# Transformer layer with latent attention, pooling, memory attention and convolutional feed-forward

A Trainium2 kernel in raw Bass, and a series of changes to it. Each change is traced through the code, then its result is given.

The kernel runs one layer as a stream of weight units: ScalarE rounds each raw weight block into `whi`, VectorE writes the remainder into `wlo`, and TensorE multiplies with both parts; the split runs at most four units ahead of it. TensorE fills PSUM banks with projections, transposes and attention scores; ScalarE evacuates most of them and applies the activation functions; VectorE does the splits, norms, rotations, softmax steps and convolutions. Pool builds the constants and masks, then multiplies the pooled branch in `bufY` by the gates in `gp_sb`, and applies the post-norm gains. Buffers such as `ropet`, `cu`, `gp_sb` and the banks `at` and `sc` are reused from trip to trip. Counting semaphores with computed thresholds order every producer and consumer, since each engine runs its own instruction stream.

## The inputs

The reference program's inputs, by name, type and shape:

~~~text
x: float32 [1, 256, 2048]
mem: float32 [1, 256, 2048]
positions: int32 [1, 256]
g_mix_pre: float32 [1, 2048]
w_in: float32 [1, 2048, 6208]
g_q_a: float32 [1, 512]
w_q_b: float32 [1, 512, 3072]
g_kv_a: float32 [1, 512]
w_kv_b: float32 [1, 512, 4096]
w_attn_br: float32 [1, 2048, 2048]
w_pool_grp: float32 [1, 4, 256, 256]
pool_scale: float32 [1, 1024]
w_pool_br: float32 [1, 1024, 2048]
w_mix_out: float32 [1, 2048, 2048]
g_mix_post: float32 [1, 2048]
g_mem_pre: float32 [1, 2048]
g_mem_kv: float32 [1, 2048]
w_mem_q: float32 [1, 2048, 2048]
w_mem_kv: float32 [1, 2048, 4096]
w_mem_o: float32 [1, 2048, 2048]
g_mem_post: float32 [1, 2048]
g_ffn_pre: float32 [1, 2048]
w_ffn_in: float32 [1, 2048, 11264]
conv_w: float32 [1, 3, 11264]
conv_b: float32 [1, 11264]
w_ffn_out: float32 [1, 5632, 2048]
g_ffn_post: float32 [1, 2048]
~~~

## The kernel

This version passes the check below. Parts that the changes do not touch are left out, as marked.

~~~python
from contextlib import ExitStack
import numpy as np
import concourse.bass as bass
from concourse import mybir
ALU = mybir.AluOpType
ACT = mybir.ActivationFunctionType
AX = mybir.AxisListType
F32 = mybir.dt.float32
F32R = mybir.dt.float32r
I32 = mybir.dt.int32
P = 128
NEG = -1.0e30
THETA = 10000.0
EPS = 1e-6
WINDOWS = (2, 4, 8, 16)
RAW_SLOTS = 4
AHEAD = 4
TWO_PI_A = 6.28125
TWO_PI_B = 0.0019350051879882812
TWO_PI_C = float(2 * np.pi - TWO_PI_A - TWO_PI_B)
ROUND = 12582912.0
def hybrid_layer(nc, a, out, x3_spill):
    S, D = a["x"].shape[1:]
    TT = S // P
    KD = D // P
    QL = a["w_q_b"].shape[1]
    KL = QL // P
    NH = 16
    NOPE, ROPE, VD = 128, 64, 128
    HALF = ROPE // 2
    PW = a["w_pool_br"].shape[1]
    KP = PW // P
    DFF = a["w_ffn_out"].shape[1]
    KF = DFF // P
    NC = 512
    ND = D // NC
    NF = DFF // NC
    QPAIR = 2 * (NOPE + ROPE)
    SCALE = float((NOPE + ROPE) ** -0.5)
    MHD = D // 4
    MSCALE = float(MHD ** -0.5)
    V_LAT = 0
    V_POOLIN = V_LAT + 2 * KD // 2
    V_KPE = V_POOLIN + 2 * KD // 2
    V_GRP = V_KPE + 4
    V_YP = V_GRP + 4
    V_ATT = V_YP + ND * KP // 2
    V_YA = V_ATT + NH // 2 * 12
    V_MIX = V_YA + ND * 8
    V_MKV = V_MIX + ND * 8
    V_MQ = V_MKV + 2 * ND * 8
    V_MO = V_MQ + ND * 8
    V_FIN = V_MO + ND * 8
    V_FOUT = V_FIN + 2 * NF * 8
    N_UNITS = V_FOUT + ND * 24
    U_LAT, U_POOLIN, U_KPE, U_YP, U_ATT = 0, 2, 4, 5, 9
    U_YA = U_ATT + 3 * NH // 2
    U_MIX = U_YA + ND
    U_MKV = U_MIX + ND
    U_MQ = U_MKV + 2 * ND
    U_MO = U_MQ + ND
    U_FIN = U_MO + ND
    U_FOUT = U_FIN + 2 * NF
    T_X, T_Q, T_C, T_D, T_Y, T_O = 0, 8, 10, 12, 16, 20
    T_MRG = T_O + NH // 2
    T_MEM = T_MRG + 8
    T_X2 = T_MEM + 8
    T_MOUT = T_X2 + 8
    T_X3 = T_MOUT + 8
    A_SET, A_KPE, A_PAIR = 0, 2, 3
    A_MK = A_PAIR + 5 * NH // 2
    A_MQ = A_MK + 2 * ND
    N_X, N_Q, N_C, N_MEM, N_Y1, N_X2, N_Y2, N_X3, N_Y3 = range(9)
    G_MIX, G_MEM, G_MEMKV, G_FFN = 0, KD, 2 * KD, 3 * KD
    G_Q, G_KV, G_POOL = 4 * KD, 4 * KD + KL, 4 * KD + 2 * KL
    NG = 4 * KD + 2 * KL + KP
    def rows(name):
        return a[name][0].rearrange("(k p) n -> p k n", p=P)
    w_in, w_qb, w_kvb = rows("w_in"), rows("w_q_b"), rows("w_kv_b")
    w_grp = a["w_pool_grp"][0].rearrange("g (c p) d -> p (g c) d", p=P)
    C_Q, C_C, C_PE, C_U = 0, QL, 2 * QL, 2 * QL + ROPE
    C_GA, C_GP = C_U + PW, C_U + PW + D
# ... lines 83 to 86 left out
    def sb(scope, name, shape, dt=F32):
        return scope.enter_context(nc.sbuf_tensor(name, shape, dt))
    def sem(name):
        return ctx.enter_context(nc.semaphore(name))
# ... lines 91 to 169 left out
    bank = [ctx.enter_context(nc.psum_tensor(f"bank{i}", [P, 512], F32)) for i in range(8)]
# ... lines 171 to 200 left out
    def filled(f):
        return f + 1 if isinstance(f, int) and f < T_Y else f + 1 - 4
    def f32(ap):
        return ap.bitcast(F32)
    SQ = {}
# ... lines 206 to 231 left out
        def column(c, w, col, n=NC, kd=KD):
            for j in range(kd // 4):
                load(c + j, j, w[:, 4 * j:4 * j + 4, bass.ds(col, n)], n)
# ... lines 235 to 274 left out
    def _(pool):
        pool.memset(ident[:, :], 0.0).then_inc(pm_step, 1)
        pool.wait_ge(pm_step, 1)
        pool.affine_select(out=ident[:, :], in_=ident[:, :], compare_op=ALU.not_equal, fill=1.0, base=0,
                           pattern=[[-1, P]], channel_multiplier=1).then_inc(ident_ok, 1)
        freq = np.float32(THETA) ** (-np.arange(0, ROPE, 2, dtype=np.float32) / np.float32(ROPE))
        for j in range(HALF):
            last = pool.memset(invf[:, j:j + 1], float(freq[j]))
        last.then_inc(consts_ok, 1)
        for g, w in enumerate(WINDOWS):
            pool.memset(pm1[:, g, :], 1.0 / w)
            last = pool.memset(pm0[:, g, w - 1:S], 1.0 / w)
            for t in range(w - 1):
                last = pool.memset(pm0[:, g, t:t + 1], 1.0 / (t + 1))
        last.then_inc(pm_step, 1)
        pool.wait_ge(pm_step, 2)
        n = 2
        for g, w in enumerate(WINDOWS):
            for pm, width in ((pm0, S), (pm1, P)):
                pool.affine_select(out=pm[:, g, :], in_=pm[:, g, :], compare_op=ALU.is_ge, fill=0.0, base=0,
                                   pattern=[[1, width]], channel_multiplier=-1).then_inc(pm_step, 1)
                n += 1
                pool.wait_ge(pm_step, n)
                pool.affine_select(out=pm[:, g, :], in_=pm[:, g, :], compare_op=ALU.is_ge, fill=0.0, base=w - 1,
                                   pattern=[[-1, width]], channel_multiplier=1).then_inc(pm_step, 1)
                n += 1
                pool.wait_ge(pm_step, n)
                pool.tensor_tensor(pm[:, g, 0:P], pm[:, g, 0:P], ident[:, :], ALU.subtract).then_inc(pm_ok, 1)
        pool.memset(mask[:, :], 0.0).then_inc(mp_ok, 1)
        pool.wait_ge(mp_ok, 1)
        for b in (0, 2):
            last = pool.affine_select(out=mask[:, b * P:(b + 1) * P], in_=mask[:, b * P:(b + 1) * P],
                                      compare_op=ALU.is_ge, fill=NEG, base=0, pattern=[[-1, P]],
                                      channel_multiplier=1)
            last.then_inc(consts_ok, 1)
        with pool.Fori(0, ND) as i:
            for t in range(TT):
                pool.wait_ge(acc_out[t], U_ATT + 6 * i + 6)
                ya = bufY[:, t, bass.ds(i * NC, NC)]
                pool.tensor_tensor(ya, ya, gp_sb[:, t, :], ALU.mult).then_inc(mp_ok, 1)
        def post(n, y, gain, k):
            pool.wait_ge(gpost_in, 16 * (k + 1))
            for j in range(ND):
                for t in range(TT):
                    pool.wait_ge(sq_done, SQ[n] + 2 * j + t + 1)
                    ya = y[:, t, j * NC:(j + 1) * NC]
                    pool.tensor_tensor(ya, ya, gain[:, j * NC:(j + 1) * NC], ALU.mult).then_inc(y_gained, 1)
        post(N_Y1, bufY, gpost, 0)
        with pool.Fori(0, ND) as i:
            pool.wait_ge(acc_out[0], U_MQ + 1 + i)
            pool.wait_ge(acc_out[1], U_MQ + 1 + i)
            pool.tensor_copy(mv_sb, memv[:, :, bass.ds(i * NC, NC)]).then_inc(mv_ok, 1)
        post(N_Y2, bufY, gpost, 1)
        post(N_Y3, y3, gpost3, 2)
    @block.tensor
    def _(pe):
        def unit(v, vs, lhs, kts, n, u, first, last):
            s = vs % AHEAD
            pe.wait_ge(lo_done, v + 1)
            for t in range(TT):
                if first and not (isinstance(u, int) and u == 0):
                    pe.wait_ge(acc_out[t], u)
                for kk, k in enumerate(kts):
                    hi, lo = lhs(0, k)[:, t * P:(t + 1) * P], lhs(1, k)[:, t * P:(t + 1) * P]
                    wh, wl = whi[:, s, kk * n:(kk + 1) * n], wlo[:, s, kk * n:(kk + 1) * n]
                    f, l = first and kk == 0, last and kk == len(kts) - 1
                    pe.matmul(acc[t][:, 0:n], hi, wh, start=f, stop=False)
                    pe.matmul(acc[t][:, 0:n], hi, wl, start=False, stop=False)
                    mm = pe.matmul(acc[t][:, 0:n], lo, wh, start=False, stop=l)
                if last and t == 0:
                    mm.then_inc(acc0_ready, 1)
            mm.then_inc(w_used, 1)
        def lhsA(part_, k):
            return actA[:, part_, k, :]
        def lhsB(part_, k):
            return actB[:, part_, k, :]
        def t_wait(f):
            if not (isinstance(f, int) and f < 2):
                pe.wait_ge(t_out, f - 1)
        def t_fill(f, fs, src, k):
            t_wait(f)
            for j in range(2):
                for t in range(TT):
                    o = j * S + t * P
                    mm = pe.transpose(tr[fs % 2][:, o:o + P], src[:, t, (k + j) * P:(k + j + 1) * P], ident[:, :])
            mm.then_inc(t_filled, 1)
        def at_wait(f):
            if not (isinstance(f, int) and f < 2):
                pe.wait_ge(at_out, f - 1)
        pe.wait_ge(ident_ok, 1)
        pe.wait_ge(g_in, 16 * 7)
        pe.transpose(at[0][:, 0:NG], grow[:, :], ident[0:NG, 0:NG]).then_inc(at_filled, 1)
        pe.wait_ge(x_in[0], 16)
        t_fill(T_X, 0, bufX, 0)
# ... lines 369 to 412 left out
        for g in range(4):
# ... lines 414 to 426 left out
            mm.then_inc(w_used, 1)
        pe.wait_ge(rope_ok, 1)
        for t in range(TT):
            mm = pe.transpose(at[A_KPE % 2][0:ROPE, t * P:(t + 1) * P], kpe[:, t, :], ident[:, :])
# ... lines 431 to 437 left out
        with pe.Fori(0, NH // 4) as i:
            for m in range(2):
                v, u, f = V_ATT + 24 * i + 12 * m, U_ATT + 6 * i + 3 * m, A_PAIR + 10 * i + 5 * m
                pair, fs = 2 * i + m, A_PAIR + 5 * m
                for k in range(12):
# ... lines 443 to 449 left out
                    if k in (5, 6):
# ... lines 451 to 454 left out
                        if k == 6:
                            pe.wait_ge(rope_ok, pair + 2)
                            at_wait(f + 2)
                        for t in range(TT):
# ... lines 459 to 479 left out
                    if k in (9, 10):
                        h = k - 9
                        pe.wait_ge(s_norm, 4 * pair + 2 * h + 2)
                        at_wait(f + 3 + h)
                        for b in range(3):
# ... lines 485 to 487 left out
                    if k == 11:
                        pe.wait_ge(at_out, f + 5)
                        t_wait(T_O + pair)
                        for h in range(2):
                            vcol = slice((2 * h + 1) * P, (2 * h + 2) * P)
# ... lines 493 to 498 left out
        def column(v, u, lhs, job):
            for k in range(8):
                unit(v + k, k, lhs, (2 * k, 2 * k + 1), NC, u, k == 0, k == 7)
                job(k)
        def nothing(k):
            pass
        def merged(n):
            def job(k):
                if k in (1, 2):
                    pe.wait_ge(mrg_ok, 2 * n + 2)
                    t_fill(T_MRG + 2 * n + k - 1, k - 1, kch, 2 * (k - 1))
            return job
        def lhs_o(h, k):
            return actB[:, h, k, :]
# ... lines 513 to 529 left out
        def mem_job(k):
            if k == 0:
                pe.wait_ge(mem_in, 16)
            t_fill(T_MEM + k, k, memv, 2 * k)
# ... lines 534 to 553 left out
        def x2_job(k):
            pe.wait_ge(res_done, 8)
            t_fill(T_X2 + k, k, bufX, 2 * k)
            mk_job(ND - 1)(k)
# ... lines 558 to 560 left out
        def mem_head(n):
            def job(k):
                if k == 0:
                    for t in range(TT):
                        pe.wait_ge(acc_out[t], U_MQ + n + 1)
                    for b in range(2):
                        at_wait(A_MQ + 2 * n + b)
                        for j in range(2):
                            for t in range(TT):
                                mm = pe.transpose(at[(A_MQ + b) % 2][:, j * S + t * P:j * S + (t + 1) * P],
                                                  mq_sb[:, t, (2 * b + j) * P:(2 * b + j + 1) * P], ident[:, :])
                        mm.then_inc(at_filled, 1)
                if k == 2:
                    pe.wait_ge(at_out, A_MQ + 2 * n + 2)
                    for t in range(TT):
                        for d in range(4):
                            mm = pe.matmul(sc[0][:, t * S:(t + 1) * S], mqT[:, d, t * P:(t + 1) * P],
                                           memk[:, 4 * n + d, :], start=(d == 0), stop=(d == 3))
                    mm.then_inc(m_filled, 1)
                if k == 4:
                    pe.wait_ge(m_norm, 2 * n + 2)
                    for b in range(2):
                        for t in range(TT):
                            mm = pe.transpose(sc[1][:, b * S + t * P:b * S + (t + 1) * P],
                                              mp_sb[:, t, b * P:(b + 1) * P], ident[:, :])
                    mm.then_inc(mpT_filled, 1)
                if k in (5, 6):
                    pe.wait_ge(mpT_out, n + 1)
                    pe.wait_ge(mv_ok, n + 1)
                    t_wait(T_MOUT + 2 * n + k - 5)
                    for j in range(2):
                        d = 2 * (k - 5) + j
                        for b in range(2):
                            mm = pe.matmul(tr[(k - 5) % 2][:, j * S:(j + 1) * S], mv_sb[:, b, d * P:(d + 1) * P],
                                           mpT[:, b, :], start=(b == 0), stop=(b == 1))
                    mm.then_inc(t_filled, 1)
            return job
        pe.wait_ge(t_out, T_X2 + 8)
        column(V_MQ, U_MQ, lhsA, nothing)
# ... lines 600 to 602 left out
        for k in range(8):
            if k == 6:
                mem_head(ND - 1)(6)
                pe.wait_ge(t_out, T_MOUT + 8)
            unit(V_MO + k, k, lhs_o, (2 * k, 2 * k + 1), NC, U_MO, k == 0, k == 7)
            if k != 6:
                mem_head(ND - 1)(k)
        with pe.Fori(1, ND) as n:
            column(V_MO + 8 * n, U_MO + n, lhs_o, nothing)
        def a_fill(m, i, banks, done):
            for t in range(TT):
                pe.wait_ge(acc_out[t], U_FIN + 2 * i + m + 1)
            if m == 1 or not isinstance(i, int) or i > 0:
                pe.wait_ge(gconv, 4 * i + 4 * m)
            for b in range(2):
                for j in range(2):
                    for t in range(TT):
                        mm = pe.transpose(banks[b][:, j * S + t * P:j * S + (t + 1) * P],
                                          a_sb[:, m, t, (2 * b + j) * P:(2 * b + j + 1) * P], ident[:, :])
                mm.then_inc(done, 1)
        def ffn_turn(i, first):
            for k in range(16):
                if first and k < 8:
                    if k < 6:
                        if k % 2 == 0:
                            pe.wait_ge(res_done, 8 + k + 4)
                        t_fill(T_X3 + k + 2, k, bufX, 2 * (k + 2))
                    pe.wait_ge(t_out, T_X3 + k + 1)
                unit(V_FIN + 16 * i + k, k, lhsA, (2 * (k % 8), 2 * (k % 8) + 1), NC, U_FIN + 2 * i + k // 8,
                     k % 8 == 0, k % 8 == 7)
                if k == 1 and not first:
                    a_fill(1, i - 1, at, ua_filled)
                if k == 9:
                    a_fill(0, i, sc, ga_filled)
        pe.wait_ge(res_done, 8 + 2)
        t_fill(T_X3, 0, bufX, 0)
        t_fill(T_X3 + 1, 1, bufX, 2)
        ffn_turn(0, True)
        with pe.Fori(1, NF) as i:
            ffn_turn(i, False)
        def lhsG(h, k):
            return gT[:, h, k, :]
        def fout(n, first):
            k0 = 0
            for k in range(24):
                kc = (2, 2, 2, 2, 2, 1)[k % 6]
                if first and k0 <= 4 * (NF - 1) < k0 + kc:
                    pe.wait_ge(f_lo, 4 * NF)
                unit(V_FOUT + 24 * n + k, k, lhsG, range(k0, k0 + kc), NC, U_FOUT + n, k == 0, k == 23)
                k0 += kc
                if first and k == 1:
                    a_fill(1, NF - 1, at, ua_filled)
        pe.wait_ge(f_lo, 4 * NF - 4)
        fout(0, True)
        with pe.Fori(1, ND) as n:
            fout(n, False)
    @block.scalar
    def _(act):
        def hi(v, vs):
            if isinstance(v, int) and v >= N_UNITS:
                return
            c = (vs // 2) % RAW_SLOTS
            turn = v // 8 if isinstance(v, int) else None
            act.wait_ge(w_loaded[c], 32 * (turn + 1))
            if v >= AHEAD:
                act.wait_ge(w_used, v - AHEAD + 1)
            act.activation(whi[:, vs % AHEAD, :], raw[:, c, vs % 2, :], ACT.Copy).then_inc(hi_done, 1)
        def hi_at(base, i, per, k):
            ks = base + k + AHEAD
            c = (ks // 2) % RAW_SLOTS
            if isinstance(i, int):
                v = ks + per * i
                if v < N_UNITS:
                    hi(v, v)
                return
            act.wait_ge(w_loaded[c], 32 * (ks // 8 + 1) + i * (4 * per))
            act.wait_ge(w_used, base + k + 1 + i * per)
            act.activation(whi[:, ks % AHEAD, :], raw[:, c, ks % 2, :], ACT.Copy).then_inc(hi_done, 1)
        def evac(u, v, dst, n=None, width=NC, func=ACT.Copy):
            if n is not None:
                act.wait_ge(rstd_done, n + 1)
            for t in range(TT):
                if t == 0:
                    act.wait_ge(acc0_ready, u + 1)
                else:
                    act.wait_ge(w_used, v + 1)
                scale = 1.0 if n is None else rstd[:, n, t:t + 1]
                act.activation(dst[t], acc[t][:, 0:width], func, scale=scale).then_inc(acc_out[t], 1)
        def square(n, k, src, dst=None):
# ... lines 692 to 694 left out
            act.activation(sc[0][:, :], src, ACT.Square,
                           accum_out=part[:, n, t, j:j + 1] if dst is None else dst).then_inc(sq_done, 1)
        def root(n):
            act.wait_ge(var_done, n + 1)
            act.activation(std[:, n, :], var[:, n, :], ACT.Sqrt).then_inc(std_done, 1)
        def t_split(f, fs, dst, scale=None, ready=None):
            if ready is None:
                act.wait_ge(t_filled, filled(f))
            else:
                act.wait_ge(w_used, ready)
            for j in range(2):
                act.activation(dst[j], tr[fs % 2][:, j * S:(j + 1) * S], ACT.Copy,
                               scale=1.0 if scale is None else gcol[:, scale + j:scale + j + 1]).then_inc(t_hi, 1)
        def at_copy(f, fs, dst, width=512, parts=P):
            act.wait_ge(at_filled, f + 1)
            act.activation(dst, at[fs % 2][0:parts, 0:width], ACT.Copy).then_inc(at_out, 1)
        act.dma_start(crow[:, 0:3, :], a["conv_w"][0].rearrange("c (f p) -> f c p", p=P)).then_inc(c_in, 16)
        act.dma_start(crow[:, 3, :], a["conv_b"][0].rearrange("(f p) -> f p", p=P)).then_inc(c_in, 16)
# ... lines 713 to 720 left out
        for k in range(16):
# ... lines 722 to 735 left out
            if k == 5:
                act.wait_ge(ang_ok, 1)
                act.activation(sinT[:, :, :], ang[:, :, :], ACT.Sin).then_inc(trig_ok, 1)
                act.activation(cosT[:, :, :], turns[:, :, :], ACT.Sin).then_inc(trig_ok, 1)
            if k % 8 == 7:
                for t in range(TT):
# ... lines 742 to 778 left out
        with act.Fori(0, NH // 4) as i:
            for m in range(2):
                v, u, f = V_ATT + 24 * i + 12 * m, U_ATT + 6 * i + 3 * m, A_PAIR + 10 * i + 5 * m
                pair, fs = 2 * i + m, A_PAIR + 5 * m
                for k in range(12):
                    if k == 1:
                        evac(u, v + 1, [q_sb[:, t, :] for t in range(TT)], N_Q, QPAIR)
                    if k == 3:
                        evac(u + 1, v + 3, [kv_sb[:, t, :] for t in range(TT)], N_C)
                    if k == 11 and m == 0:
                        evac(u + 2, v + 11, [bufX[:, t, bass.ds(i * NC, NC)] for t in range(TT)], N_X,
                             func=ACT.Sigmoid)
                    if k == 11 and m == 1:
                        act.wait_ge(mp_ok, 2 * i + 1)
                        evac(u + 2, v + 11, [gp_sb[:, t, :] for t in range(TT)], N_X, func=ACT.Sigmoid)
                    hi_at(V_ATT, i, 24, 12 * m + k)
                    if k == 5:
                        at_copy(f, fs, qkT[:, 0, :])
                    if k == 6:
                        at_copy(f + 1, fs + 1, qkT[:, 1, :])
                        at_copy(f + 2, fs, qpeT[:, :, :].rearrange("p h s -> p (h s)"), 512, ROPE)
                    if k in (8, 9):
                        h = k - 8
                        act.wait_ge(s_nmax, 2 * pair + h + 1)
                        for t in range(TT):
                            pr = prob[:, h, t * P:(2 * t + 1) * P]
# ... lines 805 to 808 left out
                    if k == 11:
                        t_split(T_O + pair, T_O + m, [actB[:, 0, 4 * i + 2 * m + j, :] for j in range(2)])
        def merged(n):
            def job(k):
                if k in (1, 2):
                    t_split(T_MRG + 2 * n + k - 1, k - 1, [actA[:, 0, 4 * n + 2 * (k - 1) + j, :] for j in range(2)])
            return job
        def nothing(k):
            pass
        def column(base, u, n, i_dst, norm, job, split=False, y=None, before=nothing):
            for k in range(8):
                before(k)
                if k == 7:
                    evac(u + n, base + 8 * n + 7, i_dst, norm)
                hi_at(base, n, 8, k)
                job(k)
                if k == 7 and y is not None:
                    for t in range(TT):
                        act.wait_ge(acc_out[t], u + n + 1)
                        act.wait_ge(sq_done, SQ[y] + 2 * n + t)
                        act.activation(sc[0][:, :], i_dst[t], ACT.Square,
                                       accum_out=part[:, y, t, bass.ds(n, 1)]).then_inc(sq_done, 1)
        def chunk(buf, n):
            return [buf[:, t, bass.ds(n * NC, NC)] for t in range(TT)]
        kch_t = [kch[:, t, :] for t in range(TT)]
        act.wait_ge(mp_ok, 2 * ND + 1)
        column(V_YA, U_YA, 0, kch_t, None, nothing)
        act.wait_ge(t_out, T_O + 8)
        act.dma_start(memv[:, :, :], memtok).then_inc(mem_in, 16)
        with act.Fori(1, ND) as n:
            column(V_YA, U_YA, n, kch_t, None, merged(n - 1))
        def mem_squares(k):
            if k == 0:
                act.wait_ge(mem_in, 16)
            square(N_MEM, k, memv[:, k % 2, k // 2 * NC:(k // 2 + 1) * NC])
# ... lines 844 to 864 left out
            def job(k):
                if k == 1:
                    for b in range(2):
                        at_copy(A_MK + 2 * n + b, A_MK + b,
                                memk[:, bass.ds(4 * n + 2 * b, 2), :].rearrange("p k s -> p (k s)"))
# ... lines 870 to 873 left out
        def x2_split(k):
            if k == 0:
                root(N_X2)
            t_split(T_X2 + k, k, [actA[:, 0, 2 * k + j, :] for j in range(2)], G_MEM + 2 * k)
            mk_job(ND - 1)(k)
# ... lines 879 to 881 left out
        def mem_head(n):
            def job(k):
                if k == 0:
                    for b in range(2):
                        at_copy(A_MQ + 2 * n + b, A_MQ + b, mqT[:, 2 * b:2 * b + 2, :].rearrange("p k s -> p (k s)"))
                if k == 3:
                    act.wait_ge(m_nmax, n + 1)
                    for t in range(TT):
                        act.activation(mp_sb[:, t, :], sc[0][:, t * S:(t + 1) * S], ACT.Exp, bias=mnmax[:, t:t + 1],
                                       scale=MSCALE, accum_out=msum[:, t:t + 1]).then_inc(m_exp, 1)
                if k == 4:
                    act.wait_ge(mpT_filled, n + 1)
                    act.activation(mpT, sc[1][:, :].rearrange("p (b s) -> p b s", b=2), ACT.Copy).then_inc(mpT_out, 1)
                if k in (5, 6):
                    t_split(T_MOUT + 2 * n + k - 5, k - 5,
                            [actB[:, 0, 4 * n + 2 * (k - 5) + j, :] for j in range(2)])
            return job
# ... lines 899 to 913 left out
        def up_job(i, k):
            q = k - 1
            act.wait_ge(f_mul, 4 * i + q + 1)
            act.activation(gT[:, 0, 4 * i + q, :], cu[:, q % 2, :], ACT.Copy).then_inc(f_hi, 1)
        def ffn_turn(i, first):
            for k in range(16):
# ... lines 920 to 935 left out
                if k == 12:
                    act.wait_ge(gconv, 4 * i + 4)
                    g = cg[:, :, :].rearrange("p f s -> p (f s)")
                    act.activation(g, g, ACT.Gelu_apprx_tanh).then_inc(gelu_ok, 1)
        root(N_Y2)
        ffn_turn(0, True)
# ... lines 942 to 944 left out
        def fout(n, first):
            for k in range(24):
                if k == 23:
                    evac(U_FOUT + n, V_FOUT + 24 * n + 23, chunk(y3, n))
                if not (isinstance(n, int) and n == ND - 1 and k >= 20):
                    hi_at(V_FOUT, n, 24, k)
                if first and k == 0:
                    act.wait_ge(w_used, V_FOUT)
                    act.dma_start(x3[:, :, :], x3_spill.rearrange("(t p) d -> p t d", p=P)).then_inc(x3_in, 16)
                if first and 1 <= k < 5:
                    up_job(NF - 1, k)
                if first and k == 6:
                    act.wait_ge(ua_filled, 2 * NF)
                    act.dma_start(gpost3, a["g_ffn_post"].broadcast_to([P, D])).then_inc(gpost_in, 16)
                if k == 23:
                    for t in range(TT):
                        act.wait_ge(acc_out[t], U_FOUT + n + 1)
                        act.wait_ge(sq_done, SQ[N_Y3] + 2 * n + t)
                        act.activation(sc[0][:, :], chunk(y3, n)[t], ACT.Square,
                                       accum_out=part[:, N_Y3, t, bass.ds(n, 1)]).then_inc(sq_done, 1)
# ... lines 965 to 970 left out
    def _(dve):
        def lo(v, vs):
            c = (vs // 2) % RAW_SLOTS
            dve.wait_ge(hi_done, v + 1)
            dve.tensor_tensor(wlo[:, vs % AHEAD, :], raw[:, c, vs % 2, :], f32(whi[:, vs % AHEAD, :]),
                              ALU.subtract).then_inc(lo_done, 1)
        def lo_at(base, i, per, k):
            v = base + k + AHEAD + i * per
            if isinstance(v, int) and v >= N_UNITS:
                return
            lo(v, base + k + AHEAD if not isinstance(v, int) else v)
        def t_split(f, fs, hi_, lo_, scale=None):
            dve.wait_ge(t_hi, 2 * f + 2)
            for j in range(2):
                src = tr[fs % 2][:, j * S:(j + 1) * S]
                if scale is None:
                    op = dve.tensor_tensor(lo_[j], src, f32(hi_[j]), ALU.subtract)
                else:
                    op = dve.scalar_tensor_tensor(out=lo_[j], in0=src, scalar=gcol[:, scale + j:scale + j + 1],
                                                  in1=f32(hi_[j]), op0=ALU.mult, op1=ALU.subtract)
            op.then_inc(t_out, 1)
        def tiles(buf, k):
            return [[buf[:, h, k + j, :] for j in range(2)] for h in range(2)]
        def norm(n, parts, width=D):
            dve.wait_ge(sq_done, SQ[n] + parts)
            dve.tensor_reduce(ssq[:, n, :], part[:, n, :, :], AX.X, ALU.add).then_inc(sum_done, 1)
            dve.wait_ge(sum_done, n + 1)
            dve.tensor_scalar(var[:, n, :], ssq[:, n, :], 1.0 / width, EPS, ALU.mult, ALU.add).then_inc(var_done, 1)
            dve.wait_ge(std_done, n + 1)
            dve.reciprocal(rstd[:, n, :], std[:, n, :]).then_inc(rstd_done, 1)
        steps = [0]
        def step(op):
            op.then_inc(rope_step, 1)
            steps[0] += 1
            dve.wait_ge(rope_step, steps[0])
        def rotate(xs, first_step, rotations):
            if not isinstance(rotations, int):
                dve.wait_ge(rope_ok, rotations)
            for h, x in enumerate(xs):
                x1, x2 = x[:, :, 0:HALF], x[:, :, HALF:ROPE]
                dve.tensor_tensor(rope_part(h, 0), x1, cosT[:, :, :], ALU.mult)
                dve.tensor_tensor(rope_part(h, 1), x2, sinT[:, :, :], ALU.mult)
                dve.tensor_tensor(rope_part(h, 2), x2, cosT[:, :, :], ALU.mult)
                last = dve.tensor_tensor(rope_part(h, 3), x1, sinT[:, :, :], ALU.mult)
            last.then_inc(rope_step, 1)
            dve.wait_ge(rope_step, first_step + 1)
            for h, x in enumerate(xs):
                dve.tensor_tensor(x[:, :, 0:HALF], rope_part(h, 0), rope_part(h, 1), ALU.subtract)
                last = dve.tensor_tensor(x[:, :, HALF:ROPE], rope_part(h, 2), rope_part(h, 3), ALU.add)
            last.then_inc(rope_ok, 1)
        def rope_part(h, j):
            return ropet[:, j, h * TT * HALF:(h + 1) * TT * HALF].rearrange("p (t c) -> p t c", t=TT)
        dve.memset(part[:, :, :, :], 0.0).then_inc(part_zero, 1)
        dve.wait_ge(at_out, 1)
        for k in range(4):
            t_split(T_X + k, k, *tiles(actA, 2 * k), G_MIX + 2 * k)
            lo(k, k)
        for k in range(16):
            if k < 4:
                t_split(T_X + k + 4, k, *tiles(actA, 2 * k + 8), G_MIX + 2 * k + 8)
            lo_at(V_LAT, 0, 16, k)
            if k == 3:
                dve.wait_ge(pos_in, 16)
                dve.wait_ge(consts_ok, 1)
                step(dve.tensor_copy(posf[:, :], pos_i[:, :]))
                for t in range(TT):
                    step(dve.tensor_scalar(ang[:, t, :], invf[:, :], posf[:, t:t + 1], None, ALU.mult))
                step(dve.tensor_scalar(turns[:, :, :], ang[:, :, :], float(1 / (2 * np.pi)), ROUND, ALU.mult, ALU.add))
                step(dve.tensor_scalar(turns[:, :, :], turns[:, :, :], ROUND, None, ALU.subtract))
                for c in (TWO_PI_A, TWO_PI_B, TWO_PI_C):
                    step(dve.scalar_tensor_tensor(out=ang[:, :, :], in0=turns[:, :, :], scalar=-c,
                                                  in1=ang[:, :, :], op0=ALU.mult, op1=ALU.add))
                step(dve.tensor_scalar(ang[:, :, :], ang[:, :, :], 3.1415925, -3.1415925, ALU.min, ALU.max))
                step(dve.scalar_tensor_tensor(out=turns[:, :, :], in0=ang[:, :, :], scalar=-1.0, in1=ang[:, :, :],
                                              op0=ALU.mult, op1=ALU.min))
                dve.tensor_scalar(turns[:, :, :], turns[:, :, :], float(np.pi / 2), None, ALU.add).then_inc(ang_ok, 1)
            if k == 4:
                norm(N_X, 8)
# ... lines 1049 to 1058 left out
        for k in range(8):
            lo_at(V_KPE, 0, 8, k)
            if k in (0, 2):
                for f in (k, k + 1):
                    t_split(T_D + f, f, *tiles(actB, 2 * f))
            if k == 3:
                dve.wait_ge(trig_ok, 2)
                for t in range(TT):
                    dve.wait_ge(acc_out[t], U_KPE + 1)
                rotate([kpe[:, :, :]], steps[0], 0)
                steps[0] += 1
            if k >= 4:
                t_split(T_Y + k - 4, k - 4, *tiles(actB, KP + 2 * (k - 4)), G_POOL + 2 * (k - 4))
        with dve.Fori(0, ND // 2) as i:
            for k in range(8):
                lo_at(V_YP, i, 8, k)
        dve.wait_ge(consts_ok, 3)
        with dve.Fori(0, NH // 4) as i:
            for m in range(2):
                u, pair = U_ATT + 6 * i + 3 * m, 2 * i + m
                def row_max(h):
                    n = 2 * pair + h
                    dve.wait_ge(s_filled, n + 1)
                    dve.tensor_tensor(prob[:, h, 0:P], sc[h][:, 0:P], mask[:, 0:P], ALU.add).then_inc(s_max, 1)
                    dve.tensor_tensor_reduce(prob[:, h, P:3 * P], sc[h][:, P:3 * P], mask[:, P:3 * P], 1.0, -3.0e38,
                                             ALU.add, ALU.max, smax[:, h, 1:2]).then_inc(s_max, 1)
                    dve.wait_ge(s_max, 3 * n + 1)
                    dve.tensor_reduce(smax[:, h, 0:1], prob[:, h, 0:P], AX.X, ALU.max).then_inc(s_max, 1)
                    dve.wait_ge(s_max, 3 * n + 3)
                    dve.tensor_scalar(nmax[:, h, :], smax[:, h, :], -SCALE, None, ALU.mult).then_inc(s_nmax, 1)
                def normalise(h):
                    n = 2 * pair + h
                    dve.wait_ge(s_exp, 2 * n + 2)
                    dve.reciprocal(rsum[:, h, :], ssum[:, h, :]).then_inc(s_rsum, 1)
                    dve.wait_ge(s_rsum, n + 1)
                    for t in range(TT):
                        o = slice(t * P, (2 * t + 1) * P)
                        dve.tensor_scalar(prob[:, h, o], prob[:, h, o], rsum[:, h, t:t + 1], None,
                                          ALU.mult).then_inc(s_norm, 1)
                for k in range(12):
                    lo_at(V_ATT, i, 24, 12 * m + k)
                    if k == 3:
                        for t in range(TT):
                            dve.wait_ge(acc_out[t], u + 1)
                        rotate([q_sb[:, :, o:o + ROPE] for o in (NOPE, 2 * NOPE + ROPE)], steps[0] + pair, pair + 1)
                    if k == 7:
                        row_max(0)
                    if k == 8:
                        row_max(1)
                        normalise(0)
                    if k == 9:
                        normalise(1)
                    if k == 11:
                        t_split(T_O + pair, T_O + m, *tiles(actB, 4 * i + 2 * m))
        def column(base, n, job):
            for k in range(8):
                lo_at(base, n, 8, k)
                job(k)
        def nothing(k):
            pass
        def merge(n):
            def job(k):
                if k == 0:
                    for t in range(TT):
                        dve.wait_ge(acc_out[t], U_YA + n + 1)
                        dve.wait_ge(mp_ok, 2 * ND + 1)
                        y, g, b = (kch[:, t, :], bufX[:, t, bass.ds(n * NC, NC)], bufY[:, t, bass.ds(n * NC, NC)])
                        dve.tensor_tensor(y, y, g, ALU.mult).then_inc(mrg_mul, 1)
                        dve.wait_ge(mrg_mul, 2 * n + t + 1)
                        dve.tensor_tensor(y, y, b, ALU.add).then_inc(mrg_ok, 1)
                if k in (1, 2):
                    t_split(T_MRG + 2 * n + k - 1, k - 1, *tiles(actA, 4 * n + 2 * (k - 1)))
            return job
        column(V_YA, 0, nothing)
        with dve.Fori(1, ND) as n:
            column(V_YA, n, merge(n - 1))
        column(V_MIX, 0, merge(ND - 1))
        def mem_split(k):
            if k == 0:
                norm(N_MEM, 8)
            t_split(T_MEM + k, k, *tiles(actB, 2 * k), G_MEMKV + 2 * k)
# ... lines 1140 to 1142 left out
        def residual(n, r, q, y, x, dst, gained):
            t, o = q % 2, slice(q // 2 * NC, (q // 2 + 1) * NC)
            dve.wait_ge(y_gained, gained + q + 1)
            dve.scalar_tensor_tensor(out=dst[:, t, o], in0=y[:, t, o], scalar=rstd[:, n, t:t + 1], in1=x[:, t, o],
                                     op0=ALU.mult, op1=ALU.add).then_inc(res_done, 1)
        def x2_job(k):
            if k == 0:
# ... lines 1150 to 1156 left out
        def x2_split(k):
            if k == 0:
                norm(N_X2, 8)
            t_split(T_X2 + k, k, *tiles(actA, 2 * k), G_MEM + 2 * k)
# ... lines 1161 to 1163 left out
        def mem_head(n):
            def job(k):
                if k == 2:
                    dve.wait_ge(m_filled, n + 1)
                    dve.tensor_reduce(mmax[:, :], sc[0][:, :].rearrange("p (t s) -> p t s", t=TT), AX.X,
                                      ALU.max).then_inc(m_max, 1)
                    dve.wait_ge(m_max, n + 1)
                    dve.tensor_scalar(mnmax[:, :], mmax[:, :], -MSCALE, None, ALU.mult).then_inc(m_nmax, 1)
                if k == 3:
                    dve.wait_ge(m_exp, 2 * n + 2)
                    dve.reciprocal(mrsum[:, :], msum[:, :]).then_inc(m_rsum, 1)
                    dve.wait_ge(m_rsum, n + 1)
                    for t in range(TT):
                        dve.tensor_scalar(mp_sb[:, t, :], mp_sb[:, t, :], mrsum[:, t:t + 1], None,
                                          ALU.mult).then_inc(m_norm, 1)
                if k in (5, 6):
                    t_split(T_MOUT + 2 * n + k - 5, k - 5, *tiles(actB, 4 * n + 2 * (k - 5)))
            return job
# ... lines 1182 to 1191 left out
        with dve.Fori(1, ND) as n:
            column(V_MO, n, nothing)
        def conv(src, dst, col, first_step, done):
            dve.tensor_scalar(dst, src, ccol[:, 2, bass.ds(col, 1)], ccol[:, 3, bass.ds(col, 1)], ALU.mult,
                              ALU.add).then_inc(conv_step, 1)
            dve.wait_ge(conv_step, first_step + 1)
            dve.scalar_tensor_tensor(out=dst[:, 1:S], in0=src[:, 0:S - 1], scalar=ccol[:, 1, bass.ds(col, 1)],
                                     in1=dst[:, 1:S], op0=ALU.mult, op1=ALU.add).then_inc(conv_step, 1)
            dve.wait_ge(conv_step, first_step + 2)
            dve.scalar_tensor_tensor(out=dst[:, 2:S], in0=src[:, 0:S - 2], scalar=ccol[:, 0, bass.ds(col, 1)],
                                     in1=dst[:, 2:S], op0=ALU.mult, op1=ALU.add).then_inc(done, 1)
        def up_lo(i, q):
            dve.wait_ge(f_hi, 4 * i + q + 1)
            dve.tensor_tensor(gT[:, 1, 4 * i + q, :], cu[:, q % 2, :], f32(gT[:, 0, 4 * i + q, :]),
                              ALU.subtract).then_inc(f_lo, 1)
        def up_job(i, k):
            q = k - 1
            if 0 <= q < 4:
                dve.wait_ge(ua_filled, 2 * i + q // 2 + 1)
                if q < 2:
                    dve.wait_ge(gelu_ok, i + 1)
                else:
                    dve.wait_ge(f_lo, 4 * i + q - 1)
                conv(at[q // 2][:, q % 2 * S:(q % 2 + 1) * S], cu[:, q % 2, :], 4 * i + KF + q, 16 * i + 8 + 2 * q,
                     uconv)
                dve.wait_ge(uconv, 4 * i + q + 1)
                dve.tensor_tensor(cu[:, q % 2, :], cu[:, q % 2, :], cg[:, q, :], ALU.mult).then_inc(f_mul, 1)
            if 1 <= q < 5:
                up_lo(i, q - 1)
        def ffn_turn(i, first):
            for k in range(16):
                if first and k < 8:
                    t_split(T_X3 + k, k, *tiles(actA, 2 * k), G_FFN + 2 * k)
                    if k in (0, 2, 4):
                        residual(N_Y2, 0, k + 2, bufY, bufX, bufX, 8)
                        residual(N_Y2, 0, k + 3, bufY, bufX, bufX, 8)
                lo_at(V_FIN, i, 16, k)
                if first and k == 6:
                    norm(N_X3, 8)
                if not first and 1 <= k < 6:
                    up_job(i - 1, k)
                if 9 <= k < 13:
                    q = k - 9
                    dve.wait_ge(ga_filled, 2 * i + q // 2 + 1)
                    conv(sc[q // 2][:, q % 2 * S:(q % 2 + 1) * S], cg[:, q, :], 4 * i + q, 16 * i + 2 * q, gconv)
        norm(N_Y2, 8)
# ... lines 1238 to 1243 left out
        def fout(n, first):
            for k in range(24):
                if not (isinstance(n, int) and n == ND - 1 and k >= 20):
                    lo_at(V_FOUT, n, 24, k)
                if first and 1 <= k < 6:
                    up_job(NF - 1, k)
# ... lines 1250 to 1259 left out
_INS = ["x", "mem", "positions", "g_mix_pre", "w_in", "g_q_a", "w_q_b", "g_kv_a", "w_kv_b", "w_attn_br",
        "w_pool_grp", "pool_scale", "w_pool_br", "w_mix_out", "g_mix_post", "g_mem_pre", "g_mem_kv", "w_mem_q",
        "w_mem_kv", "w_mem_o", "g_mem_post", "g_ffn_pre", "w_ffn_in", "conv_w", "conv_b", "w_ffn_out", "g_ffn_post"]
def kernel(**inputs):
# ... lines 1264 to 1267 left out
    for name in _INS:
        v = np.ascontiguousarray(inputs[name])
        arrays[f"in_{name}"] = v
        aps[name] = nc.dram_tensor(f"in_{name}", v.shape, mybir.dt.from_np(v.dtype), kind="ExternalInput").ap()
    shape = inputs["x"].shape
    out = nc.dram_tensor("out_x", shape, F32, kind="ExternalOutput").ap()
    spill = nc.dram_tensor("x3_spill", shape[1:], F32, kind="Internal").ap()
# ... lines 1275 to 1278 left out
~~~

## The check

Each version is built for the chip and then run in the instruction-level simulator with its race detector on. The run must end, and the outputs must be finite and agree with the reference within bounds. A version can fail by a data race (a PSUM bank conflict among them), a semaphore race, a deadlock, NaN or inf, wrong values, a read of memory that it has not written, or a refusal by the build. The simulator fills memory that was never written with NaN and refuses most reads of bytes that still belong to an earlier tile.

## Change 1, to the kernel above

~~~diff
--- before.py
+++ after.py
@@ -300,8 +300,8 @@
                 n += 1
                 pool.wait_ge(pm_step, n)
                 pool.tensor_tensor(pm[:, g, 0:P], pm[:, g, 0:P], ident[:, :], ALU.subtract).then_inc(pm_ok, 1)
-        pool.memset(mask[:, :], 0.0).then_inc(mp_ok, 1)
-        pool.wait_ge(mp_ok, 1)
+        pool.memset(mask[:, :], 0.0).then_inc(pm_step, 1)
+        pool.wait_ge(pm_step, n + 1)
         for b in (0, 2):
             last = pool.affine_select(out=mask[:, b * P:(b + 1) * P], in_=mask[:, b * P:(b + 1) * P],
                                       compare_op=ALU.is_ge, fill=NEG, base=0, pattern=[[-1, P]],
@@ -609,11 +609,10 @@
                 mem_head(ND - 1)(k)
         with pe.Fori(1, ND) as n:
             column(V_MO + 8 * n, U_MO + n, lhs_o, nothing)
-        def a_fill(m, i, banks, done):
+        def a_fill(m, i, banks, done, freed):
             for t in range(TT):
                 pe.wait_ge(acc_out[t], U_FIN + 2 * i + m + 1)
-            if m == 1 or not isinstance(i, int) or i > 0:
-                pe.wait_ge(gconv, 4 * i + 4 * m)
+            pe.wait_ge(freed, 4 * i)
             for b in range(2):
                 for j in range(2):
                     for t in range(TT):
@@ -631,9 +630,9 @@
                 unit(V_FIN + 16 * i + k, k, lhsA, (2 * (k % 8), 2 * (k % 8) + 1), NC, U_FIN + 2 * i + k // 8,
                      k % 8 == 0, k % 8 == 7)
                 if k == 1 and not first:
-                    a_fill(1, i - 1, at, ua_filled)
+                    a_fill(1, i - 1, at, ua_filled, uconv)
                 if k == 9:
-                    a_fill(0, i, sc, ga_filled)
+                    a_fill(0, i, sc, ga_filled, gconv)
         pe.wait_ge(res_done, 8 + 2)
         t_fill(T_X3, 0, bufX, 0)
         t_fill(T_X3 + 1, 1, bufX, 2)
@@ -651,7 +650,7 @@
                 unit(V_FOUT + 24 * n + k, k, lhsG, range(k0, k0 + kc), NC, U_FOUT + n, k == 0, k == 23)
                 k0 += kc
                 if first and k == 1:
-                    a_fill(1, NF - 1, at, ua_filled)
+                    a_fill(1, NF - 1, at, ua_filled, uconv)
         pe.wait_ge(f_lo, 4 * NF - 4)
         fout(0, True)
         with pe.Fori(1, ND) as n:
@@ -789,7 +788,7 @@
                         evac(u + 2, v + 11, [bufX[:, t, bass.ds(i * NC, NC)] for t in range(TT)], N_X,
                              func=ACT.Sigmoid)
                     if k == 11 and m == 1:
-                        act.wait_ge(mp_ok, 2 * i + 1)
+                        act.wait_ge(mp_ok, 2 * i)
                         evac(u + 2, v + 11, [gp_sb[:, t, :] for t in range(TT)], N_X, func=ACT.Sigmoid)
                     hi_at(V_ATT, i, 24, 12 * m + k)
                     if k == 5:
@@ -831,7 +830,7 @@
         def chunk(buf, n):
             return [buf[:, t, bass.ds(n * NC, NC)] for t in range(TT)]
         kch_t = [kch[:, t, :] for t in range(TT)]
-        act.wait_ge(mp_ok, 2 * ND + 1)
+        act.wait_ge(mp_ok, 2 * ND)
         column(V_YA, U_YA, 0, kch_t, None, nothing)
         act.wait_ge(t_out, T_O + 8)
         act.dma_start(memv[:, :, :], memtok).then_inc(mem_in, 16)
@@ -1004,8 +1003,7 @@
             steps[0] += 1
             dve.wait_ge(rope_step, steps[0])
         def rotate(xs, first_step, rotations):
-            if not isinstance(rotations, int):
-                dve.wait_ge(rope_ok, rotations)
+            dve.wait_ge(rope_ok, rotations)
             for h, x in enumerate(xs):
                 x1, x2 = x[:, :, 0:HALF], x[:, :, HALF:ROPE]
                 dve.tensor_tensor(rope_part(h, 0), x1, cosT[:, :, :], ALU.mult)
@@ -1072,7 +1070,7 @@
         with dve.Fori(0, ND // 2) as i:
             for k in range(8):
                 lo_at(V_YP, i, 8, k)
-        dve.wait_ge(consts_ok, 3)
+        dve.wait_ge(consts_ok, 2)
         with dve.Fori(0, NH // 4) as i:
             for m in range(2):
                 u, pair = U_ATT + 6 * i + 3 * m, 2 * i + m
@@ -1121,7 +1119,7 @@
                 if k == 0:
                     for t in range(TT):
                         dve.wait_ge(acc_out[t], U_YA + n + 1)
-                        dve.wait_ge(mp_ok, 2 * ND + 1)
+                        dve.wait_ge(mp_ok, 2 * ND)
                         y, g, b = (kch[:, t, :], bufX[:, t, bass.ds(n * NC, NC)], bufY[:, t, bass.ds(n * NC, NC)])
                         dve.tensor_tensor(y, y, g, ALU.mult).then_inc(mrg_mul, 1)
                         dve.wait_ge(mrg_mul, 2 * n + t + 1)
@@ -1208,12 +1206,9 @@
             q = k - 1
             if 0 <= q < 4:
                 dve.wait_ge(ua_filled, 2 * i + q // 2 + 1)
-                if q < 2:
-                    dve.wait_ge(gelu_ok, i + 1)
-                else:
-                    dve.wait_ge(f_lo, 4 * i + q - 1)
                 conv(at[q // 2][:, q % 2 * S:(q % 2 + 1) * S], cu[:, q % 2, :], 4 * i + KF + q, 16 * i + 8 + 2 * q,
                      uconv)
+                dve.wait_ge(gelu_ok, i + 1)
                 dve.wait_ge(uconv, 4 * i + q + 1)
                 dve.tensor_tensor(cu[:, q % 2, :], cu[:, q % 2, :], cg[:, q, :], ALU.mult).then_inc(f_mul, 1)
             if 1 <= q < 5:
~~~

The change moves the mask memset's increment from mp_ok to pm_step, lowers the mp_ok and consts_ok thresholds by one, makes a_fill wait on a per-bank semaphore, makes rotate's wait unconditional, and drops up_job's f_lo wait. Two things are to be checked: whether both affine_select blocks of mask are complete before row_max reads them, and whether conv overwrites cu only after its earlier readers have finished.

`consts_ok` receives three increments from Pool: one after the `HALF` memsets of `invf`, and one from `last.then_inc(consts_ok, 1)` in each pass of `for b in (0, 2)`. The mask memset takes `pm_step` from 18 to 19, which is `n + 1`, so it is complete before either select starts. `dve.wait_ge(consts_ok, 2)` is met by the `invf` memsets and the `b = 0` select. In the first pair `row_max(0)` reads `mask[:, P:3 * P]`, and the `b = 2` select writes columns 2P to 3P of that range. The Trainium skill's GPSIMD page says that a completion gates only what waits on that instruction's semaphore; `s_filled` guards the scores in `sc[h]`. VectorE can therefore read the last block while Pool still writes it.

At `q = 2`, `conv` writes `cu[:, 0, :]`, which `up_lo(i, 0)` of the previous job reads, and its `f_lo` increment is no longer awaited. That is a second race, but `up_job` belongs to the feed-forward, after the attention loop on VectorE's queue, so the mask read is met first.

Verdict: it fails with a data race.

Result: the version failed with a data race.

~~~text
RaceCondition: Single-core race (core 0)
READ(mask) without proper synchronization with prior op WRITE(mask) which is Pool instruction #100, but this READ is only synchronized with Pool instructions through #99.
Prior Instruction I-1006 :  PL TensorScalarAffineSelect out=[dt.float32@mask_set+256:[[384, 128], [1, 128]]] in=[R[Pool_val_-246811958_1007], dt.float32@mask_set+256:[[384, 128], [1, 128]]] base=0 pattern=[[-1, 128]] channel_multiplier=1 compare_op=AluOpType.is_ge fill_value=nan  update:S[consts_ok]++1
[cut]
~~~

## Change 2, to the kernel above

This one passes the check and is taken as given; some later changes start from it.

~~~diff
--- before.py
+++ after.py
@@ -1004,8 +1004,7 @@
             steps[0] += 1
             dve.wait_ge(rope_step, steps[0])
         def rotate(xs, first_step, rotations):
-            if not isinstance(rotations, int):
-                dve.wait_ge(rope_ok, rotations)
+            dve.wait_ge(rope_ok, rotations)
             for h, x in enumerate(xs):
                 x1, x2 = x[:, :, 0:HALF], x[:, :, HALF:ROPE]
                 dve.tensor_tensor(rope_part(h, 0), x1, cosT[:, :, :], ALU.mult)
~~~

## Change 3, to the kernel above

~~~diff
--- before.py
+++ after.py
@@ -647,12 +647,12 @@
             for k in range(24):
                 kc = (2, 2, 2, 2, 2, 1)[k % 6]
                 if first and k0 <= 4 * (NF - 1) < k0 + kc:
-                    pe.wait_ge(f_lo, 4 * NF)
+                    pe.wait_ge(f_lo, 2 * NF)
                 unit(V_FOUT + 24 * n + k, k, lhsG, range(k0, k0 + kc), NC, U_FOUT + n, k == 0, k == 23)
                 k0 += kc
                 if first and k == 1:
                     a_fill(1, NF - 1, at, ua_filled)
-        pe.wait_ge(f_lo, 4 * NF - 4)
+        pe.wait_ge(f_lo, 2 * NF - 2)
         fout(0, True)
         with pe.Fori(1, ND) as n:
             fout(n, False)
~~~

The change lowers the tensor engine's two waits on f_lo around fout, from 4 * NF - 4 to 2 * NF - 2 and from 4 * NF to 2 * NF. Two things are to be checked: whether every gT chunk below 4 * (NF - 1) is written before the first fout units read it, and whether the last four gT[:, 1] chunks are written before the matmuls that read them.

The 24 steps of `(2, 2, 2, 2, 2, 1)` cover 44 chunks, so `NF` is 11 and the waits become 20 and 22. Every `unit` also runs `pe.wait_ge(lo_done, v + 1)`. For `V_FOUT` that increment comes from `lo_at(V_FIN, i, 16, k)` at `k = 12` of the turn `i = NF - 1`. In the same turn VectorE issued `up_job(i - 1, k)` for `k` from 1 to 5, whose `up_lo` calls finish the chunks below 40. VectorE's queue is strict FIFO, so the increment on that later `lo` also covers the `up_lo` writes before it. Each `up_lo` had waited for `f_hi`, so ScalarE's half of `gT` is covered too.

Chunk 40 is first read at `k = 21`, where `k0` is 39 and `kc` is 2. That unit waits for the `lo` of `V_FOUT + 21`, issued by `lo_at` at `k = 17` of `fout(0, True)`. `up_job(NF - 1, k)` runs at `k` from 1 to 5 and writes chunks 40 to 43 there, twelve steps earlier. The wait on `lo_done` orders both groups of reads.

Verdict: it passes the check.

Result: the version passed the check.

## Change 4, on top of change 2

~~~diff
--- before.py
+++ after.py
@@ -609,11 +609,10 @@
                 mem_head(ND - 1)(k)
         with pe.Fori(1, ND) as n:
             column(V_MO + 8 * n, U_MO + n, lhs_o, nothing)
-        def a_fill(m, i, banks, done):
+        def a_fill(m, i, banks, done, freed):
             for t in range(TT):
                 pe.wait_ge(acc_out[t], U_FIN + 2 * i + m + 1)
-            if m == 1 or not isinstance(i, int) or i > 0:
-                pe.wait_ge(gconv, 4 * i + 4 * m)
+            pe.wait_ge(freed, 4 * i)
             for b in range(2):
                 for j in range(2):
                     for t in range(TT):
@@ -631,9 +630,9 @@
                 unit(V_FIN + 16 * i + k, k, lhsA, (2 * (k % 8), 2 * (k % 8) + 1), NC, U_FIN + 2 * i + k // 8,
                      k % 8 == 0, k % 8 == 7)
                 if k == 1 and not first:
-                    a_fill(1, i - 1, at, ua_filled)
+                    a_fill(1, i - 1, at, ua_filled, uconv)
                 if k == 9:
-                    a_fill(0, i, sc, ga_filled)
+                    a_fill(0, i, sc, ga_filled, gconv)
         pe.wait_ge(res_done, 8 + 2)
         t_fill(T_X3, 0, bufX, 0)
         t_fill(T_X3 + 1, 1, bufX, 2)
@@ -651,7 +650,7 @@
                 unit(V_FOUT + 24 * n + k, k, lhsG, range(k0, k0 + kc), NC, U_FOUT + n, k == 0, k == 23)
                 k0 += kc
                 if first and k == 1:
-                    a_fill(1, NF - 1, at, ua_filled)
+                    a_fill(1, NF - 1, at, ua_filled, uconv)
         pe.wait_ge(f_lo, 4 * NF - 4)
         fout(0, True)
         with pe.Fori(1, ND) as n:
@@ -789,7 +788,7 @@
                         evac(u + 2, v + 11, [bufX[:, t, bass.ds(i * NC, NC)] for t in range(TT)], N_X,
                              func=ACT.Sigmoid)
                     if k == 11 and m == 1:
-                        act.wait_ge(mp_ok, 2 * i + 1)
+                        act.wait_ge(mp_ok, 2 * i)
                         evac(u + 2, v + 11, [gp_sb[:, t, :] for t in range(TT)], N_X, func=ACT.Sigmoid)
                     hi_at(V_ATT, i, 24, 12 * m + k)
                     if k == 5:
@@ -831,7 +830,7 @@
         def chunk(buf, n):
             return [buf[:, t, bass.ds(n * NC, NC)] for t in range(TT)]
         kch_t = [kch[:, t, :] for t in range(TT)]
-        act.wait_ge(mp_ok, 2 * ND + 1)
+        act.wait_ge(mp_ok, 2 * ND)
         column(V_YA, U_YA, 0, kch_t, None, nothing)
         act.wait_ge(t_out, T_O + 8)
         act.dma_start(memv[:, :, :], memtok).then_inc(mem_in, 16)
@@ -1120,7 +1119,7 @@
                 if k == 0:
                     for t in range(TT):
                         dve.wait_ge(acc_out[t], U_YA + n + 1)
-                        dve.wait_ge(mp_ok, 2 * ND + 1)
+                        dve.wait_ge(mp_ok, 2 * ND)
                         y, g, b = (kch[:, t, :], bufX[:, t, bass.ds(n * NC, NC)], bufY[:, t, bass.ds(n * NC, NC)])
                         dve.tensor_tensor(y, y, g, ALU.mult).then_inc(mrg_mul, 1)
                         dve.wait_ge(mrg_mul, 2 * n + t + 1)
@@ -1207,12 +1206,10 @@
             q = k - 1
             if 0 <= q < 4:
                 dve.wait_ge(ua_filled, 2 * i + q // 2 + 1)
-                if q < 2:
-                    dve.wait_ge(gelu_ok, i + 1)
-                else:
-                    dve.wait_ge(f_lo, 4 * i + q - 1)
+                dve.wait_ge(f_lo, 4 * i + max(q - 1, 0))
                 conv(at[q // 2][:, q % 2 * S:(q % 2 + 1) * S], cu[:, q % 2, :], 4 * i + KF + q, 16 * i + 8 + 2 * q,
                      uconv)
+                dve.wait_ge(gelu_ok, i + 1)
                 dve.wait_ge(uconv, 4 * i + q + 1)
                 dve.tensor_tensor(cu[:, q % 2, :], cu[:, q % 2, :], cg[:, q, :], ALU.mult).then_inc(f_mul, 1)
             if 1 <= q < 5:
~~~

The change gives a_fill a freed semaphore, uconv for at and gconv for sc, lowers three mp_ok thresholds by one, and makes up_job wait on f_lo before conv and on gelu_ok after it. Two things are to be checked: whether mp_ok's thresholds match the increments that Pool makes before each guarded access, and whether conv overwrites cu only after its earlier readers have finished.

`pool.memset(mask[:, :], 0.0).then_inc(mp_ok, 1)` still adds the first count to `mp_ok`. Pool's loop then adds two per trip, one multiply by `gp_sb[:, t, :]` for each `t`, so trip 0 brings the count to 2 and then 3. ScalarE writes both halves of `gp_sb` at `m == 1`, `k == 11`, after `act.wait_ge(mp_ok, 2 * i)`. In its trip 1 that threshold is 2, which the memset and the `t = 0` multiply supply. The `t = 1` multiply of trip 0 may still be reading `gp_sb[:, 1, :]`, and `evac` waits beyond that only on `rstd_done`, `acc0_ready` and `w_used`. ScalarE can overwrite the gates under Pool's read.

The same missing count is a second fault in `merge(ND - 1)`: 8 of 9 increments leave the last `bufY` multiply open. It lies after the attention loop, so the gate buffer is met first.

For `cu`, the `f_lo` thresholds are 4i, 4i, 4i + 1 and 4i + 2 for `q` from 0 to 3. Each includes the `up_lo` that last read the slot, so `conv` is ordered there.

Verdict: it fails with a data race.

Result: the version failed with a data race.

~~~text
RaceCondition: Single-core race (core 0)
WRITE(gp_sb) without proper synchronization with prior op READ(gp_sb) which is Pool instruction #102, but this WRITE is only synchronized with Pool instructions through #101.
Prior Instruction I-1027 :  PL TensorTensor out=[dt.float32@bufY_set:R[Pool_tmp_1032][[4096, 128], [1, 512]]] in=[dt.float32@bufY_set:R[Pool_tmp_1032][[4096, 128], [1, 512]], dt.float32@gp_sb_set+512:[[1024, 128], [1, 512]]] op=AluOpType.mult  update:S[mp_ok]++1
Current Instruction I-6163 : ACT Activation wait:S[w_used]>=R[Activation_tmp_6160] out=[dt.float32@gp_sb_set+512:[[1024, 128], [1, 512]]] in=[dt.float32@bank1_set:[[512, 128], [1, 512]], 0, dt.float32@rstd_set+1:[[18, 128], [1, 1]], 0] func=ActivationFunctionType.Sigmoid  update:S[acc1_out]++1
~~~

## Change 5, on top of change 2

~~~diff
--- before.py
+++ after.py
@@ -300,8 +300,8 @@
                 n += 1
                 pool.wait_ge(pm_step, n)
                 pool.tensor_tensor(pm[:, g, 0:P], pm[:, g, 0:P], ident[:, :], ALU.subtract).then_inc(pm_ok, 1)
-        pool.memset(mask[:, :], 0.0).then_inc(mp_ok, 1)
-        pool.wait_ge(mp_ok, 1)
+        pool.memset(mask[:, :], 0.0).then_inc(pm_step, 1)
+        pool.wait_ge(pm_step, n + 1)
         for b in (0, 2):
             last = pool.affine_select(out=mask[:, b * P:(b + 1) * P], in_=mask[:, b * P:(b + 1) * P],
                                       compare_op=ALU.is_ge, fill=NEG, base=0, pattern=[[-1, P]],
@@ -609,11 +609,10 @@
                 mem_head(ND - 1)(k)
         with pe.Fori(1, ND) as n:
             column(V_MO + 8 * n, U_MO + n, lhs_o, nothing)
-        def a_fill(m, i, banks, done):
+        def a_fill(m, i, banks, done, freed):
             for t in range(TT):
                 pe.wait_ge(acc_out[t], U_FIN + 2 * i + m + 1)
-            if m == 1 or not isinstance(i, int) or i > 0:
-                pe.wait_ge(gconv, 4 * i + 4 * m)
+            pe.wait_ge(freed, 4 * i)
             for b in range(2):
                 for j in range(2):
                     for t in range(TT):
@@ -631,9 +630,9 @@
                 unit(V_FIN + 16 * i + k, k, lhsA, (2 * (k % 8), 2 * (k % 8) + 1), NC, U_FIN + 2 * i + k // 8,
                      k % 8 == 0, k % 8 == 7)
                 if k == 1 and not first:
-                    a_fill(1, i - 1, at, ua_filled)
+                    a_fill(1, i - 1, at, ua_filled, uconv)
                 if k == 9:
-                    a_fill(0, i, sc, ga_filled)
+                    a_fill(0, i, sc, ga_filled, gconv)
         pe.wait_ge(res_done, 8 + 2)
         t_fill(T_X3, 0, bufX, 0)
         t_fill(T_X3 + 1, 1, bufX, 2)
@@ -651,7 +650,7 @@
                 unit(V_FOUT + 24 * n + k, k, lhsG, range(k0, k0 + kc), NC, U_FOUT + n, k == 0, k == 23)
                 k0 += kc
                 if first and k == 1:
-                    a_fill(1, NF - 1, at, ua_filled)
+                    a_fill(1, NF - 1, at, ua_filled, uconv)
         pe.wait_ge(f_lo, 4 * NF - 4)
         fout(0, True)
         with pe.Fori(1, ND) as n:
@@ -789,7 +788,7 @@
                         evac(u + 2, v + 11, [bufX[:, t, bass.ds(i * NC, NC)] for t in range(TT)], N_X,
                              func=ACT.Sigmoid)
                     if k == 11 and m == 1:
-                        act.wait_ge(mp_ok, 2 * i + 1)
+                        act.wait_ge(mp_ok, 2 * i)
                         evac(u + 2, v + 11, [gp_sb[:, t, :] for t in range(TT)], N_X, func=ACT.Sigmoid)
                     hi_at(V_ATT, i, 24, 12 * m + k)
                     if k == 5:
@@ -831,7 +830,7 @@
         def chunk(buf, n):
             return [buf[:, t, bass.ds(n * NC, NC)] for t in range(TT)]
         kch_t = [kch[:, t, :] for t in range(TT)]
-        act.wait_ge(mp_ok, 2 * ND + 1)
+        act.wait_ge(mp_ok, 2 * ND)
         column(V_YA, U_YA, 0, kch_t, None, nothing)
         act.wait_ge(t_out, T_O + 8)
         act.dma_start(memv[:, :, :], memtok).then_inc(mem_in, 16)
@@ -1120,7 +1119,7 @@
                 if k == 0:
                     for t in range(TT):
                         dve.wait_ge(acc_out[t], U_YA + n + 1)
-                        dve.wait_ge(mp_ok, 2 * ND + 1)
+                        dve.wait_ge(mp_ok, 2 * ND)
                         y, g, b = (kch[:, t, :], bufX[:, t, bass.ds(n * NC, NC)], bufY[:, t, bass.ds(n * NC, NC)])
                         dve.tensor_tensor(y, y, g, ALU.mult).then_inc(mrg_mul, 1)
                         dve.wait_ge(mrg_mul, 2 * n + t + 1)
@@ -1207,12 +1206,9 @@
             q = k - 1
             if 0 <= q < 4:
                 dve.wait_ge(ua_filled, 2 * i + q // 2 + 1)
-                if q < 2:
-                    dve.wait_ge(gelu_ok, i + 1)
-                else:
-                    dve.wait_ge(f_lo, 4 * i + q - 1)
                 conv(at[q // 2][:, q % 2 * S:(q % 2 + 1) * S], cu[:, q % 2, :], 4 * i + KF + q, 16 * i + 8 + 2 * q,
                      uconv)
+                dve.wait_ge(gelu_ok, i + 1)
                 dve.wait_ge(uconv, 4 * i + q + 1)
                 dve.tensor_tensor(cu[:, q % 2, :], cu[:, q % 2, :], cg[:, q, :], ALU.mult).then_inc(f_mul, 1)
             if 1 <= q < 5:
~~~

The change moves the mask memset's increment to pm_step and lowers the mp_ok thresholds to match, gives a_fill a per-bank semaphore, removes up_job's f_lo wait and moves its gelu_ok wait after conv. Two things are to be checked: whether conv overwrites cu only after its earlier readers have finished, and whether waiting on uconv alone ensures that at is free before a_fill writes it.

`cu` has two slots, and `conv` for chunk `q` writes `cu[:, q % 2, :]`. At `k = 2`, `up_job` handles `q = 1` and ends with `up_lo(i, 0)`, which reads `cu[:, 0, :]` and increments `f_lo`. At `k = 3`, `q` is 2: the job waits for `ua_filled`, and the first `tensor_scalar` of `conv` writes `cu[:, 0, :]`. The `ua_filled` count depends on `acc_out` and on `uconv` at 4i, both older than that read. The `lo_at` between them waits for `hi_done`, whose chain through `w_used` reaches back to a `lo` issued four steps earlier. The moved `gelu_ok` wait comes after `conv`. No semaphore orders the read before the overwrite. The Trainium skill's VectorE page draws an operation's last input as consumed before the next issues, so a chip may keep the value; it is the race detector's rule that breaks.

For `at`, each `conv` increments `uconv` on its third and last read of `src`, four times a turn. `pe.wait_ge(freed, 4 * i)` thus covers all reads of the earlier turns, and that place holds.

Verdict: it fails with a data race.

Result: the version failed with a data race.

~~~text
RaceCondition: Single-core race (core 0)
WRITE(cu) without proper synchronization with prior op READ(cu) which is DVE instruction #842, but this WRITE is only synchronized with DVE instructions through #841.
Prior Instruction I-9210 : DVE TensorTensor out=[dt.float32r@gT_set:R[DVE_tmp_9221][[22528, 128], [1, 256]]] in=[dt.float32@cu_set:[[512, 128], [1, 256]], dt.float32@gT_set:R[DVE_tmp_9215][[22528, 128], [1, 256]]] op=AluOpType.subtract  update:S[f_lo]++1
[cut]
~~~
